# A change to a kernel

A Trainium2 kernel in Tile for eight cores. Each change is traced through the code before it is run; then its result is given, and at the end why.

## The inputs

From the reference program:

~~~python
D_MODEL = 1024
BATCH = 1
SEQ = 256
DEPTH = 2
N_HEADS = 16
HEAD_DIM = D_MODEL // N_HEADS
MOBA_BLOCK = 256
MOBA_TOPK = 3
Q_CHUNK = 32
ROPE_THETA = 10000.0
RWKV_HEAD = 64
RWKV_HEADS = D_MODEL // RWKV_HEAD
DECAY_LORA = 64
AAA_LORA = 64
GATE_LORA = 128
LNX_EPS = 64e-5
D_FF = ((8 * D_MODEL // 3 + 127) // 128) * 128
CONV_WIDTH = 3
N_MIXERS = 2
N_ATTN_LAYERS = (DEPTH + N_MIXERS - 1) // N_MIXERS
N_RWKV_LAYERS = DEPTH // N_MIXERS
RMS_EPS = 1e-6
kernel_name = 'moba_rwkv7_convffn_hybrid'
_first_inputs = setup_float32
_narrow_inputs = setup_float32
~~~

The reference program's inputs, by name, type and shape, before any split over the cores:

~~~text
x: bfloat16 [1, 256, 1024]
norm_mix: bfloat16 [2, 1024]
norm_ffn: bfloat16 [2, 1024]
norm_final: bfloat16 [1024]
attn_w_qkv: bfloat16 [1, 1024, 3072]
attn_w_o: bfloat16 [1, 1024, 1024]
rwkv_mu: bfloat16 [1, 6, 1024]
rwkv_w_rkv: bfloat16 [1, 3, 1024, 1024]
rwkv_w0: bfloat16 [1, 1024]
rwkv_w1: bfloat16 [1, 1024, 64]
rwkv_w2: bfloat16 [1, 64, 1024]
rwkv_a0: bfloat16 [1, 1024]
rwkv_a1: bfloat16 [1, 1024, 64]
rwkv_a2: bfloat16 [1, 64, 1024]
rwkv_g1: bfloat16 [1, 1024, 128]
rwkv_g2: bfloat16 [1, 128, 1024]
rwkv_k_k: bfloat16 [1, 1024]
rwkv_k_a: bfloat16 [1, 1024]
rwkv_r_k: bfloat16 [1, 16, 64]
rwkv_lnx_w: bfloat16 [1, 1024]
rwkv_lnx_b: bfloat16 [1, 1024]
rwkv_w_o: bfloat16 [1, 1024, 1024]
ffn_w_gate: bfloat16 [2, 1024, 2816]
ffn_w_up: bfloat16 [2, 1024, 2816]
ffn_conv_w: bfloat16 [2, 3, 2816]
ffn_conv_b: bfloat16 [2, 2816]
ffn_w_down: bfloat16 [2, 2816, 1024]
~~~

## The kernel

This version passes the check below. Parts that the changes do not touch are left out, as marked.

~~~python
import contextlib
import itertools
import math
import ml_dtypes
import numpy as np
import concourse.bass as bass
from concourse import mybir
BF = mybir.dt.bfloat16
F32 = mybir.dt.float32
HF = mybir.dt.float16
I32 = mybir.dt.int32
ALU = mybir.AluOpType
ACTF = mybir.ActivationFunctionType
AX = mybir.AxisListType
CORES = ("core_a", "core_b", "hbm")
S, D, FL = 256, 1024, 352
KT = 8
MT = ((0, 128), (128, 128), (256, 96))
HS = 64.0
XS = 16.0
KAPPA = math.exp(-0.5)
def input_shard_spec():
# ... lines 23 to 50 left out
    eye = np.eye(128, dtype=np.float32)
    i, j = p[:, None], p[None, :]
    causal = np.where(j > i, np.float32(-1e30), np.float32(0.0))
    same64 = (i // 64) == (j // 64)
# ... lines 55 to 68 left out
def kernel(tc, ins, outs):
    nc = tc.nc
    out = outs[0]
    V, A, G, T = nc.vector, nc.scalar, nc.gpsimd, nc.tensor
    cb_np, cnames, rope_np = _constants()
    with tc.sbuf_pool(name="w", bufs=1) as W, tc.psum_pool(name="ps", bufs=8) as PS:
        _body(tc, nc, ins, out, W, PS, V, A, G, T, cb_np, cnames, rope_np)
def _body(tc, nc, ins, out, W, PS, V, A, G, T, cb_np, cnames, rope_np):
    stack = contextlib.ExitStack()
    pools = [W]
    def phase(name):
        stack.close()
        pools[0] = stack.enter_context(tc.sbuf_pool(name=name, bufs=1, reuse_waits="tile"))
    def sb(name, shape, dt=BF, tag=None):
        return pools[0].tile(list(shape), dt, name=name, tag=tag or name)
    def wsb(name, shape, dt=BF, tag=None):
        return W.tile(list(shape), dt, name=name, tag=tag or name)
    def ps(name, dt=F32):
        return PS.tile([128, 512 if dt == F32 else 1024], dt, name=name, tag="ps")
    def mm(o, l, r, start=True, stop=True):
        return T.matmul(o, l, r, start=start, stop=stop)
    def act(o, i, f=ACTF.Copy, **k):
        return A.activation(o, i, f, **k)
    groups = [list(range(8))]
# ... lines 93 to 107 left out
    C = {n: cbt[:, k, :] for k, n in enumerate(cnames)}
    eye = eyeb[:]
# ... lines 110 to 117 left out
    def load_qkv(n):
        nc.sync.dma_start(
            out=wqkv[:, n, :, :],
            in_=ins["attn_w_qkv"][0, :, bass.ds(pid128 + n * D, 128)].rearrange("(j p) c -> p j c", p=128))
# ... lines 122 to 127 left out
    wo = [wsb("wo0", [128, KT, 128]), wsb("wo1", [128, KT, 128])]
# ... lines 129 to 135 left out
    def ld(out, in_, after=None):
        i = nc.sync.dma_start(out=out, in_=in_)
        if after is not None:
            tc.add_manual_dep(i.ins, after.ins.name,
                              mybir.DependencyInfo(mybir.DependencyClass.Sync, mybir.DependencyReason.DATA),
                              reason="pace the loads")
    def load_cb(after=None):
        ld(cbt[:], cb_d[:, 256:].rearrange("p (n c) -> p n c", c=128), after)
    def load_gu(l, after=None):
        ld(wg[l][:], ins["ffn_w_gate"][l, :, :].rearrange("(j p) c -> p j c", p=128), after)
        ld(wu[l][:], ins["ffn_w_up"][l, :, :].rearrange("(j p) c -> p j c", p=128), after)
    def load_down(l, after=None, ms=(0, 1, 2)):
        dv = ins["ffn_w_down"][l, :, :].rearrange("(r f) c -> f r c", r=8)
        for m in ms:
            o, w = MT[m]
            ld(wd[l][0:w, :, m, :], dv[o:o + w, :, :], after)
    def load_rkv(ns, after=None):
        for n in ns:
            c = (256, 128, 384)[n]
            ld(wall[:, :, c:c + 128], ins["rwkv_w_rkv"][0, n, :, :].rearrange("(j p) c -> p j c", p=128), after)
    def load_lora(after=None):
        for nme, c, n in (("rwkv_w1", 0, 64), ("rwkv_a1", 64, 64)):
            ld(wall[:, :, c:c + n], ins[nme][0, :, :].rearrange("(j p) c -> p j c", p=128), after)
    def load_g1(after=None):
        ld(wall[:, :, 512:640], ins["rwkv_g1"][0, :, :].rearrange("(j p) c -> p j c", p=128), after)
    def load_wo1(after=None):
        ld(wo[1][:], ins["rwkv_w_o"][0, :, :].rearrange("(j p) c -> p j c", p=128), after)
        ld(gfin[:], ins["norm_final"][bass.ds(pid128, 128)].partition_broadcast(128), after)
    vec = wsb("vec", [96, 128])
    vec2 = wsb("vec2", [8, FL])
# ... lines 166 to 168 left out
    NR = {}
    row = 0
    def vrow(name, ap, n):
        nonlocal row
        nc.gpsimd.dma_start(out=vec[row:row + n, :], in_=ap)
        NR[name] = row
        row += n
# ... lines 176 to 182 left out
    ld(xs[:], ins["x"][0, :, bass.ds(pid128, 128)].rearrange("(i p) c -> p i c", p=128))
    ld(wo[0][:], ins["attn_w_o"][0, :, :].rearrange("(j p) c -> p j c", p=128))
    ld(gv[0:1, :], ins["norm_ffn"][0:1, bass.ds(pid128, 128)])
    ld(gv[1:2, :], ins["norm_mix"][1:2, bass.ds(pid128, 128)])
    ld(gv[2:3, :], ins["norm_ffn"][1:2, bass.ds(pid128, 128)])
    load_lora()
    def load_mix(after):
        load_down(0, after, (1, 2))
        load_rkv((1,), after)
        load_cb(after)
        ld(l2[0:64, :], ins["rwkv_w2"][0, :, :], after)
        ld(l2[64:128, :], ins["rwkv_a2"][0, :, :], after)
        ld(g2[:], ins["rwkv_g2"][0, :, :], after)
        load_rkv((0,), after)
    e_attn = wsb("e_attn", [128, 2, 8, 128], HF)
    e_h = [wsb(f"e_h{k}", [128, 2, 8, 128], HF) for k in range(3)]
    e_ss = [wsb(f"e_ss{k}", [8, S]) for k in range(3)]
    e_act = [[wsb(f"e_act{l}_{m}", [128, 8, S], HF) for m in range(3)] for l in range(2)]
    e_z = wsb("e_z", [128, 2, 8, 128], HF)
    e_fin = wsb("e_fin", [128, 2, 8, 65], F32)
    shared = [e_attn, e_fin, e_z] + e_h + e_ss + e_act[0] + e_act[1]
    with tc.collective(replica_groups=groups, shared_outs=[t[:] for t in shared], sems=21) as cc:
        sems = list(cc.sems)
        stack2 = contextlib.ExitStack()
        stack2.enter_context(tc.manual_schedule(
            engines={mybir.EngineType.PE, mybir.EngineType.Activation, mybir.EngineType.DVE, mybir.EngineType.Pool}))
        def send(dst, src, pat):
            s = sems.pop(0)
            inc = cc.remote_dma_broadcast_einops(dst, src, remote_sem=s, repeat=pat)
            cc.wait_inc(s, inc, acquire=[dst])
        def ag(dst, src):
            send(dst, src, "R p f -> S p R f")
# ... lines 215 to 218 left out
        V.memset(cst[:, 3:4], math.log(HS))
        def rsqrt(o, i, eps, scale=1.0, post=None):
            act(o, i, ACTF.Ln, scale=scale, bias=cst[:, eps:eps + 1])
            if post is None:
                act(o, o, ACTF.Exp, scale=-0.5)
            else:
                act(o, o, ACTF.Exp, scale=-0.5, bias=post)
        A.preload_act_table_set("natural_log_exp_and_others")
        wcount = itertools.count()
        zt = wsb("zt", [128, S], HF)
        V.memset(zt[:], 0.0)
        def warm(n, w=S):
            p = ps(f"warm{next(wcount)}")
            return [mm(p[:, 0:w], zt[:, 0:128], zt[:, 0:w]) for _ in range(n)]
        warm(10)
        V.memset(zc[:, 0, :], 0.0)
        ones = wsb("ones", [8, 128])
        V.memset(ones[:], 1.0)
        onesd = wsb("onesd", [128, 1])
        V.memset(onesd[:], 1.0 / D)
        nmt = ps("nmt", BF)
        T.transpose(nmt[:, 0:8], nmr[:], eyeb[0:8, 0:8])
        nm0 = wsb("nm0", [128, 8], F32)
        V.tensor_scalar(out=nm0[:], in0=nmt[:, 0:8], scalar1=1.0 / XS, scalar2=None, op0=ALU.mult)
        V.tensor_copy(eyef[:], eyeb[:])
        V.tensor_copy(eyeh[:], eyeb[:])
        gsel = wsb("gsel", [128, 3], F32)
        vc = wsb("vc", [128, 96], F32)
        vc2 = wsb("vc2", [128, 24], F32)
        def columns():
            vt = ps("vt", BF)
            T.transpose(vt[:, 0:96], vec[:], eye[0:96, 0:96])
            V.tensor_copy(vc[:], vt[:, 0:96])
            vt2 = ps("vt2", BF)
            for m, (o, w) in enumerate(MT):
                T.transpose(vt2[0:w, 8 * m:8 * m + 8], vec2[:, o:o + w], eye[0:8, 0:8])
            V.tensor_copy(vc2[:, 0:16], vt2[:, 0:16])
            V.tensor_copy(vc2[0:96, 16:24], vt2[0:96, 16:24])
            pgv = ps("pgv", BF)
            T.transpose(pgv[:, 0:4], gv[:], eye[0:4, 0:4])
            V.tensor_scalar(out=gsel[:], in0=pgv[:, 0:3], scalar1=1.0 / HS, scalar2=None, op0=ALU.mult)
        def col(name, k=0, n=1, p=128):
            return vc[0:p, NR[name] + k:NR[name] + k + n]
# ... lines 262 to 269 left out
        def turn(i):
            for k in range(KT):
                T.transpose(x3[2 if i == 1 and k > 4 else i][:, k, :], x_sb[:, i, k * 128:(k + 1) * 128], eyeb[:])
        def xin(i, k, n):
            V.tensor_tensor(out=xT[:, k:k + n, i * 128:(i + 1) * 128], in0=x3[i][:, k:k + n, :],
                            in1=nm0[:, k:k + n].unsqueeze(2).to_broadcast([128, n, 128]), op=ALU.mult)
        def rotate(n):
            V.tensor_copy(wrot[:, n, :, :].rearrange("p k (h x f) -> p (k h) x f", h=2, x=2),
                          wqkv[:, n, :, :].rearrange("p k (h x f) -> p (k h) x f", h=2, x=2)[:, :, ::-1, :])
# ... lines 279 to 299 left out
        def qmm(p, w, i):
            for k in range(KT):
                mm(p[:, 128 * i:128 * i + 128], w[:, k, :], xT[:, k, 128 * i:128 * i + 128],
                   i == 0 and k == 0, i == 1 and k == KT - 1)
        def roped(n):
            sc_ = 0.125 if n == 0 else 1.0
            V.scalar_tensor_tensor(out=rt1[:, n, :], in0=pq[n][:, 0:S], scalar=sc_, in1=rpr[:, 0, :], op0=ALU.mult, op1=ALU.mult)
            V.scalar_tensor_tensor(out=rt2[:, n, :], in0=prt[n][:, 0:S], scalar=sc_, in1=rpr[:, 1, :], op0=ALU.mult, op1=ALU.mult)
            V.tensor_tensor(out=qr[:, n, :], in0=rt1[:, n, :], in1=rt2[:, n, :], op=ALU.add)
# ... lines 309 to 342 left out
        def rowmax(n):
            w = 128 * (n // 2 + 1)
            V.tensor_reduce(out=nmx[:, n:n + 1], in_=sc[n][:, 0:w], axis=AX.X, op=ALU.max, negate=True)
            pr[n] = sb(f"pr{n}", [128, w], HF)
            act(pr[n][:], sc[n][:, 0:w], ACTF.Exp, bias=nmx[:, n:n + 1], accum_out=sm[:, n:n + 1])
        def diag(n, eng=V):
            V.reciprocal(rsm[:, n:n + 1], sm[:, n:n + 1])
            dgn[n] = sb(f"dgn{n}", [128, 128], HF)
            eng.tensor_scalar(out=dgn[n][:], in0=eyeh[:], scalar1=rsm[:, n:n + 1], scalar2=1.0, op0=ALU.mult, op1=ALU.mult)
        pt = [ps("pt0"), ps("pt10"), ps("pt11")]
        pT = [sb("pT0", [128, 2, 128], HF), sb("pT1", [128, 2, 2, 128], HF)]
# ... lines 354 to 360 left out
        rowmax(3)
        warm(8)
        for h in range(2):
            mm(pt[0][:, 128 * h:128 * h + 128], pr[h][:], dgn[h][:])
        V.tensor_copy(pT[0][:], pt[0][:, 0:S].rearrange("p (h t) -> p h t", h=2))
        diag(2)
        warm(3)
        for h in range(2):
            hp = slice(64 * h, 64 * h + 64)
            mm(po[0][hp, 0:128], vv[:, 0, hp], pT[0][:, h, :])
        act(aT[:, 0, :], po[0][:, 0:128])
        ag(e_attn[:, 0], aT[:, 0, :])
        diag(3)
        for h in range(2):
# ... lines 375 to 377 left out
            if h == 0:
                act(pT[1][:, h], src)
                warm(1)
            else:
                V.tensor_copy(pT[1][:, h], src)
                load_down(0, j, (0,))
                warm(2)
        for h in range(2):
            hp = slice(64 * h, 64 * h + 64)
            mm(po[1][hp, 0:128], vv[:, 0, hp], pT[1][:, h, 0, :], True, False)
            mm(po[1][hp, 0:128], vv[:, 1, hp], pT[1][:, h, 1, :], False, True)
        V.tensor_copy(aT[:, 1, :], po[1][:, 0:128])
        ag(e_attn[:, 1], aT[:, 1, :])
        columns()
        hf = [wsb(f"hf{k}", [128, S], F32) for k in range(3)]
        def emit_h(k, ph, gcol, halves=None):
            hb = wsb(f"hb{k}", [128, 2, 128], HF, tag="hb")
            sq = wsb(f"sq{k}", [128, 2, 128], tag="sq")
            for i in range(2):
                if halves is not None:
                    halves(i)
                act(hb[:, i, :], ph[i][:, 0:128], ACTF.Copy, scale=gcol)
                ag(e_h[k][:, i], hb[:, i, :])
                act(sq[:, i, :], ph[i][:, 0:128], ACTF.Square)
                V.tensor_copy(hf[k][:, 128 * i:128 * i + 128], ph[i][:, 0:128])
            warm(4)
            pss = ps(f"pss{k}")
            mm(pss[0:1, 0:S], onesd[:], sq[:].rearrange("p i t -> p (i t)"))
            ssb = wsb(f"ssb{k}", [1, S], tag="ssb")
            V.tensor_copy(ssb[:], pss[0:1, 0:S])
            send(e_ss[k][:], ssb[:], "R p f -> S (R p) f")
        def rstd(k):
            prs = ps(f"prs{k}")
            mm(prs[:, 0:S], ones[:], e_ss[k][:])
            r = wsb(f"rstd{k}", [128, S], F32)
            rsqrt(r[:], prs[:, 0:S], 0, post=cst[:, 3:4])
            return r
        dgs = {}
        def conv_taps(l):
            dgs[l] = wsb(f"dgs{l}", [128, 3, 3, 128])
            for m, (o, w) in enumerate(MT):
                for c in range(3):
                    V.tensor_scalar(out=dgs[l][0:w, m, c, 0:w], in0=eye[0:w, 0:w],
                                    scalar1=vc2[0:w, 8 * m + 3 * l + c:8 * m + 3 * l + c + 1], scalar2=None, op0=ALU.mult)
        def ffn(l, resid, down, hook=None):
            eh, hk = e_h[2 * l], 2 * l
            pg, pu, sl, gs = {}, {}, {}, {}
            r = None
            def part(p, wt, m, i):
                o, w = MT[m]
                for k in range(KT):
                    j = mm(p[0:w, 128 * i:128 * i + 128], wt[:, k, o:o + w], eh[:, i, k, :],
                           i == 0 and k == 0, i == 1 and k == KT - 1)
                return j
            def whole(p, wt, m):
                o, w = MT[m]
                for k in range(KT):
                    mm(p[0:w, 0:S].rearrange("p (i t) -> p i t", i=2), wt[:, k, o:o + w], eh[:, :, k, :], k == 0, k == KT - 1)
            def gate_out(m):
                o, w = MT[m]
                gs[m] = wsb(f"gs{l}{m}", [128, S + 2], HF, tag=f"gs{m}")
                V.memset(gs[m][:, 0:2], 0.0)
                V.tensor_tensor(out=gs[m][0:w, 2:S + 2], in0=pg[m][0:w, 0:S], in1=r[0:w, :], op=ALU.mult)
            def conv(m):
                o, w = MT[m]
                pc = ps(f"pc{l}{m}")
                for c in range(3):
                    mm(pc[0:w, 0:S], dgs[l][0:w, m, c, 0:w], gs[m][0:w, c:c + S], c == 0, c == 2)
                s0 = wsb(f"s0{l}{m}", [128, S], HF if m == 0 else F32, tag=f"s0{m}")
                act(s0[0:w, :], pc[0:w, 0:S], ACTF.Silu, bias=vc2[0:w, 8 * m + 6 + l:8 * m + 7 + l])
                if m == 0:
                    sl[m] = s0
                else:
                    sl[m] = wsb(f"sl{l}{m}", [128, S], F32, tag=f"sl{m}")
                    V.tensor_tensor(out=sl[m][0:w, :], in0=s0[0:w, :], in1=r[0:w, :], op=ALU.mult)
            def fin(m, src):
                o, w = MT[m]
                ab = wsb(f"ab{l}{m}", [128, S], HF, tag=f"ab{m}")
                V.tensor_tensor(out=ab[0:w, :], in0=src[0:w, 0:S], in1=sl[m][0:w, :], op=ALU.mult)
                ag(e_act[l][m][0:w, :, :], ab[0:w, :])
# ... lines 458 to 462 left out
            part(pg[0], wg[l], 0, 1)
            A.preload_act_table_set("silu_and_others")
            part(pu[0], wu[l], 0, 1)
            gate_out(0)
# ... lines 467 to 481 left out
            whole(pu[2], wu[l], 2)
            A.preload_act_table_set("natural_log_exp_and_others")
            fin(2, pu[2])
            resid()
            for m in range(2):
                for c in range(8):
                    for i in range(2):
                        j = down(m, c, MT[m][1], i)
                    if m == 0 and c == 0 and hook is not None:
                        hook(j)
        wA = wall
        wB = wsb("wB", [128, KT, 640])
        BLK = {"k": (128, 128, 2), "w": (0, 64, 1), "a": (64, 64, 4), "r": (256, 128, 0), "g": (512, 128, 5), "v": (384, 128, 3)}
        def prep_mul(eng, b, k):
            c, n, mu = BLK[b]
            o, i, sc_ = wB[:, k, c:c + n], wall[:, k, c:c + n], col("mu", 8 * mu + k)
            if eng is A:
                act(o, i, ACTF.Copy, scale=sc_)
            elif eng is G:
                G.tensor_scalar(out=o, in0=i, scalar1=sc_, scalar2=1.0, op0=ALU.mult, op1=ALU.mult)
            else:
                V.tensor_scalar(out=o, in0=i, scalar1=sc_, scalar2=None, op0=ALU.mult)
        def prep_sub(b, eng=V):
            c, n, mu = BLK[b]
            eng.tensor_tensor(out=wA[:, :, c:c + n], in0=wall[:, :, c:c + n], in1=wB[:, :, c:c + n], op=ALU.subtract)
        def prep_block(b):
            for k in range(KT):
                prep_mul(V, b, k)
            prep_sub(b)
        hv = wsb("hv", [128, 4], F32)
        V.tensor_scalar(out=hv[:, 0:1], in0=col("rwkv_w0"), scalar1=0.5, scalar2=None, op0=ALU.mult)
        V.tensor_scalar(out=hv[:, 1:2], in0=col("rwkv_a0"), scalar1=0.5, scalar2=None, op0=ALU.mult)
        V.tensor_scalar(out=hv[:, 2:3], in0=col("rwkv_k_a"), scalar1=0.5, scalar2=None, op0=ALU.mult)
        V.tensor_scalar(out=hv[:, 3:4], in0=col("rwkv_k_a"), scalar1=-0.5, scalar2=1.0, op0=ALU.mult, op1=ALU.add)
        lnb2 = wsb("lnb2", [128, S], F32)
        G.tensor_copy(lnb2[:], col("rwkv_lnx_b").to_broadcast([128, S]))
        conv_taps(0)
        ph = [ps("ph00"), ps("ph01")]
        for i in range(2):
            mm(ph[i][:, 0:128], xs[:, i, :], eye, True, False)
        warm(8)
        def wo_part(l, ph, e):
            def run(i):
                for r in range(8):
                    j = mm(ph[i][:, 0:128], wo[l][:, r, :], e[:, i, r, :], False, r == 7)
                if l == 0 and i == 1:
                    load_mix(j)
            return run
        emit_h(0, ph, gsel[:, 0:1], wo_part(0, ph, e_attn))
        conv_taps(1)
        prep_block("w")
        prep_block("a")
        ph1 = [ps("ph10"), ps("ph11")]
        def resid0():
            for i in range(2):
                mm(ph1[i][:, 0:128], eyef[:], hf[0][:, 128 * i:128 * i + 128], True, False)
        def down0(m, c, w, i):
            return mm(ph1[i][:, 0:128], wd[0][0:w, c, m, :], e_act[0][m][0:w, c, 128 * i:128 * i + 128],
                      False, m == 2 and c == 7)
        def last0(i):
            for c in range(8):
                down0(2, c, MT[2][1], i)
        ffn(0, resid0, down0, load_g1)
        for k in range(KT):
            prep_mul(A, "r", k)
        prep_block("k")
        emit_h(1, ph1, gsel[:, 1:2], last0)
        j = warm(9)[4]
        load_rkv((2,), j)
        load_wo1(j)
        load_gu(1, j)
        load_down(1, j)
        phase("rwkv")
        HP = (slice(0, 64), slice(64, 128))
        NC4 = range(4)
        def ch(ap):
            return ap.rearrange("p (c t) -> p c t", c=4)
        def bc4(m):
            return m.unsqueeze(1).to_broadcast([128, 4, 64])
        cs = sb("cs", [128, S + 1], F32)
        V.memset(cs[:, 0:1], 0.0)
        xn = sb("xn", [128, KT, S + 1], HF)
        V.memset(xn[:, :, 0:1], 0.0)
        prep_sub("r")
        for k in range(KT):
            prep_mul(A, "g", k)
        e1 = e_h[1]
        pk = ps("pk")
        def halves(p):
            return p.rearrange("p (i t) -> p i t", i=2)
        def raw_k(i):
            for k in range(KT):
                for a, w in ((0, wB), (256, wA)):
                    mm(pk[:, a + 128 * i:a + 128 * i + 128], w[:, k, 128:256], e1[:, i, k, :],
                       i == 0 and k == 0 and a == 0, i == 1 and k == KT - 1 and a == 256)
        def raw_l(p, k):
            mm(halves(p[:, 0:S]), wB[:, k, 0:128], e1[:, :, k, :], k == 0, False)
            mm(halves(p[:, S:2 * S]), wA[:, k, 0:128], e1[:, :, k, :], False, k == KT - 1)
        mixk, mixl = sb("mixk", [128, 2 * S + 1], HF), sb("mixl", [128, 2 * S + 1], HF)
        V.memset(mixk[:, 0:1], 0.0)
        V.memset(mixl[:, 0:1], 0.0)
        def mixed(dst, t, p):
            V.tensor_tensor(out=t[:, 1:2 * S + 1].rearrange("p (a t) -> p a t", a=2), in0=p[:, :].rearrange("p (a t) -> p a t", a=2),
                            in1=r1[:].unsqueeze(1).to_broadcast([128, 2, S]), op=ALU.mult)
            V.tensor_tensor(out=dst[:], in0=t[:, 0:S], in1=t[:, S + 1:2 * S + 1], op=ALU.add)
        def pmm(p, c, k):
            mm(p, wA[:, k, c:c + 128], xn[:, k, 1:S + 1], k == 0, False)
            return mm(p, wB[:, k, c:c + 128], xn[:, k, 0:S], False, k == KT - 1)
        def proj(name, c, between={}):
            p = ps(name)[:, 0:S]
            for k in range(KT):
                if k in between:
                    between[k]()
                pmm(p, c, k)
            return p
        raw_k(0)
        r1 = rstd(1)
        raw_k(1)
        prep_sub("g")
        kr = sb("kr", [128, S], HF)
        mixed(kr, mixk, pk)
        ksq = sb("ksq", [128, S])
        act(ksq[:], kr[:], ACTF.Square, scale=col("rwkv_k_k"))
        for k in range(KT):
            eng = G if k % 3 == 2 else V
            eng.tensor_tensor(out=halves(xn[:, k, 1:S + 1]), in0=e1[:, :, k, :], in1=halves(r1[:]), op=ALU.mult)
            if k == 1:
                pn = ps("pn")
                yy = sb("yy", [128, 4], F32)
                pl = ps("pl")
                for q in range(KT):
                    if q == 6:
                        for i in range(2):
                            mm(pn[:, 2 * i:2 * i + 2], ksq[:, 128 * i:128 * i + 128], C["same64"][:, 0:128:64])
                    raw_l(pl, q)
                V.tensor_scalar(out=yy[:], in0=pn[:, 0:4], scalar1=1e-24, scalar2=None, op0=ALU.max)
                act(yy[:], yy[:], ACTF.Ln)
                act(yy[:], yy[:], ACTF.Exp, scale=-0.5)
        A.preload_act_table_set("exp_and_others")
        rnb = sb("rnb", [128, 4, 64], F32)
        G.tensor_copy(rnb[:], yy[:].unsqueeze(2).to_broadcast([128, 4, 64]))
        lsum, lo = sb("lsum", [128, S], HF), sb("lo", [64, S], HF)
        mixed(lsum, mixl, pl)
        act(lo[:], lsum[0:64, :], ACTF.Tanh)
        for k in range(3):
            prep_mul(A, "v", k)
        pwa = ps("pwa")
        pal = ps("pal")
        prn = ps("prn")
        def loras():
            mm(pwa[:, 0:S], l2[0:64, :], lo[:])
            mm(pal[:, 0:S], l2[64:128, :], lsum[64:128, :])
        def rnorm():
            for i in range(2):
                mm(prn[:, 128 * i:128 * i + 128], rnb[:, 2 * i:2 * i + 2, :].rearrange("p h k -> p (h k)"), eyef[:])
        pr_ = proj("pr", 256, {4: rnorm, 6: loras})
        kk = sb("kk", [128, S], F32)
        V.scalar_tensor_tensor(out=kk[:], in0=kr[:], scalar=col("rwkv_k_k"), in1=prn[:, 0:S], op0=ALU.mult, op1=ALU.mult)
        th = sb("th", [128, 2, S], F32)
        act(th[:, 0, :], pwa[:, 0:S], ACTF.Tanh, scale=0.5, bias=hv[:, 0:1])
        act(th[:, 1, :], pal[:, 0:S], ACTF.Tanh, scale=0.5, bias=hv[:, 1:2])
        for k in range(3, KT):
            prep_mul(V if k % 2 else A, "v", k)
        prep_sub("v", G)
        V.tensor_tensor_scan(out=cs[:, 1:S + 1], data0=onesf[:], data1=th[:, 0, :], initial=0.0, op0=ALU.add, op1=ALU.add)
        csm = sb("csm", [128, 4, 65], F32)
        mid = cs[:, 32:S:64].unsqueeze(2)
        V.tensor_tensor(out=csm[:, :, 0:64], in0=ch(cs[:, 0:S]), in1=mid.to_broadcast([128, 4, 64]), op=ALU.subtract)
        V.tensor_tensor(out=csm[:, :, 64:65], in0=cs[:, 64:S + 1:64].unsqueeze(2), in1=mid, op=ALU.subtract)
        dc = sb("dc", [128, 3], F32)
        V.tensor_tensor(out=dc[:], in0=cs[:, 96:S:64], in1=cs[:, 32:192:64], op=ALU.subtract)
        ee = sb("ee", [128, 4, 65], F32)
        ei = sb("ei", [128, 4, 64], F32)
        act(ei[:], csm[:, :, 1:65], ACTF.Exp, scale=0.5 * KAPPA)
        act(ee[:], csm[:], ACTF.Exp, scale=-0.5 * KAPPA)
        fst = sb("fst", [128, 3], F32)
        act(fst[:], dc[:], ACTF.Exp, scale=-0.5 * KAPPA)
        kf = sb("kf", [128, S], F32)
        G.tensor_scalar(out=kf[:], in0=th[:, 1, :], scalar1=hv[:, 2:3], scalar2=hv[:, 3:4], op0=ALU.mult, op1=ALU.add)
        pv = proj("pv_", 384)
        bb = sb("bb", [128, S], F32)
        V.scalar_tensor_tensor(out=bb[:], in0=th[:, 1, :], scalar=1.0, in1=kk[:], op0=ALU.add, op1=ALU.mult)
        bt = sb("bt", [128, 4, 64])
        V.scalar_tensor_tensor(out=bt[:], in0=ch(bb[:]), scalar=0.5, in1=ei[:], op0=ALU.mult, op1=ALU.mult)
        AR = sb("AR", [128, 4, 2, 64])
        V.scalar_tensor_tensor(out=AR[:, :, 0, :], in0=ch(kk[:]), scalar=-1.0, in1=ee[:, :, 0:64], op0=ALU.mult, op1=ALU.mult)
        k2 = sb("k2", [128, S], F32)
        G.tensor_tensor(out=k2[:], in0=kr[:], in1=kf[:], op=ALU.mult)
        kt = sb("kt", [128, 4, 64])
        G.tensor_tensor(out=kt[:], in0=ch(k2[:]), in1=ei[:], op=ALU.mult)
        V.tensor_tensor(out=AR[:, :, 1, :], in0=ch(pr_), in1=ee[:, :, 1:65], op=ALU.mult)
        vT = sb("vT", [128, S], HF)
        act(vT[:], pv)
        def bmm(o, L, R, start=True, stop=True, cs_=NC4):
            for c in cs_:
                for h in HP:
                    mm(o(h, c), L[h, c, :], R[h, c, :], start is True or (start == 0 and c == cs_[0]),
                       stop is True or (stop == 0 and c == cs_[-1]))
        def bank(name):
            p = ps(name)
            return p, (lambda h, c: p[h, 64 * c:64 * c + 64])
        def pk4(name, dt=HF):
            return sb(name, [128, 4, 64], dt)
        def wide(p):
            return p[:, :].rearrange("p (c a t) -> p c a t", c=4, a=2)
        def flat(a):
            return a.rearrange("p c t -> p (c t)")
        def step(name, dst, L, R, eng, add=None):
            p, f = bank(name)
            if add is not None:
                mm(p[:, 0:S], eye, flat(add[:]), True, False)
            bmm(f, L, R, True if add is None else None, True if add is None else 0)
            if eng == "A":
                act(flat(dst[:]), p[:, 0:S])
            else:
                V.tensor_copy(flat(dst[:]), p[:, 0:S])
        gA, fA = bank("gA")
        bmm(fA, AR[:, :, 0, :], bt)
        gAT, fAT = bank("gAT")
        bmm(fAT, bt, AR[:, :, 0, :])
        pgl = ps("pgl")[:, 0:S]
        def gproj(*ks):
            for k in ks:
                pmm(pgl, 512, k)
        AT, A0, AO, RB, E1 = pk4("AT"), pk4("A0"), pk4("AO"), pk4("RB"), pk4("E1")
        MK = sb("MK", [128, 4, 2, 64], HF)
        A2, A2t, A4, A4t, A8 = pk4("A2"), pk4("A2t"), pk4("A4"), pk4("A4t"), pk4("A8")
        E2, E4, DD, NN, NT, N2T = pk4("E2"), pk4("E4"), pk4("DD"), pk4("NN"), pk4("NT"), pk4("N2T")
        Z0, Z1, Z2, Z3 = pk4("Z0"), pk4("Z1"), pk4("Z2"), pk4("Z3")
        W1, W2, W3 = pk4("W1", BF), pk4("W2", BF), pk4("W3", BF)
        Vc = pk4("Vc")
        gproj(0, 1)
        V.tensor_tensor(out=A0[:], in0=ch(gA[:, 0:S]), in1=bc4(C["l16"][:, 0:64]), op=ALU.mult)
        V.tensor_tensor(out=AT[:], in0=ch(gAT[:, 0:S]), in1=bc4(C["u16"][:, 0:64]), op=ALU.mult)
        G.tensor_tensor(out=E1[:], in0=AT[:], in1=bc4(C["eye64"][:, 0:64]), op=ALU.add)
        ptr = ps("ptr", BF)
        for n, src in enumerate((AR[:, :, 0, :], bt)):
            for c in range(4 if n == 0 else 3):
                for h in HP:
                    q = (0, 4)[n] + c
                    T.transpose(ptr[h, 64 * q:64 * q + 64], src[h, c, :], eye[h, h])
        step("pA2", A2, AT, A0, "V")
        step("pA2t", A2t, A0, AT, "A")
        for c in range(3):
            for h in HP:
                T.transpose(ptr[h, 64 * (7 + c):64 * (7 + c) + 64], kt[h, c, :], eye[h, h])
        gK, _ = bank("gK")
        for c in NC4:
            for h in HP:
                mm(gK[h, 128 * c:128 * c + 128], kt[h, c, :], AR[h, c, :, :].rearrange("p a t -> p (a t)"))
        V.tensor_tensor(out=AO[:], in0=ch(gA[:, 0:S]), in1=bc4(C["lo16"][:, 0:64]), op=ALU.mult)
        gproj(2)
        pvt, fvt = bank("pvt")
        for c in NC4:
            for h in HP:
                mm(fvt(h, c), vT[h, 64 * c:64 * c + 64], C["cen"][h, 0:64])
        step("pA4", A4, A2t, A2, "V")
        step("pA4t", A4t, A2, A2t, "A")
        step("pE2", E2, A2, E1, "A", add=E1)
        V.tensor_tensor(out=MK[:, :, 0, :], in0=wide(gK)[:, :, 0, :], in1=bc4(C2["mk"][:, 0, :]), op=ALU.mult)
        gproj(3, 4)
        step("pA8", A8, A4t, A4, "A")
        gproj(5)
        step("pE4", E4, A4, E2, "V", add=E2)
        tok = sb("tok", [128, 10, 64])
        act(Vc[:], ch(pvt[:, 0:S]))
        gR, fR = bank("gR")
        bmm(fR, bt, AR[:, :, 1, :])
        Bk, Kk = tok[:, 4:7, :], tok[:, 7:10, :]
        gproj(6, 7)
        bp = sb("bp", [128, S], HF)
        V.scalar_tensor_tensor(out=bp[:], in0=pr_, scalar=col("rwkv_r_k"), in1=k2[:], op0=ALU.mult, op1=ALU.mult)
        step("pDD", DD, A8, E4, "V", add=E4)
        act(tok[:].rearrange("p a b -> p (a b)"), ptr[:, 0:640])
        step("pZ0", Z0, MK[:, :, 0, :], Vc, "A")
        gl = sb("gl", [128, S], F32)
        glb = sb("glb", [128, S], HF)
        V.tensor_tensor(out=MK[:, :, 1, :], in0=wide(gK)[:, :, 1, :], in1=bc4(C2["mk"][:, 1, :]), op=ALU.mult)
        step("pNT", NT, AO, DD, "V")
        step("pNN", NN, DD, AO, "A")
        step("pW1", W1, DD, tok[:, 0:4, :], "A")
        step("pZ1", Z1, DD, Z0, "V")
        act(gl[:], pgl, ACTF.Tanh, scale=0.5)
        G.tensor_scalar(out=glb[:], in0=gl[:], scalar1=0.5, scalar2=0.5, op0=ALU.mult, op1=ALU.add)
        pbo = ps("pbo")
        mm(pbo[:, 0:S], C["same64"], bp[:])
        warm(2)
        step("pN2T", N2T, NN, NT, "V")
        step("pW2", W2, NT, W1, "A", add=W1)
        A.preload_act_table_set("natural_log_exp_and_others")
        step("pZ2", Z2, NT, Z1, "V", add=Z1)
        V.tensor_tensor(out=RB[:], in0=ch(gR[:, 0:S]), in1=bc4(C["uin"][:, 0:64]), op=ALU.mult)
        warm(1)
        step("pW3", W3, N2T, W2, "V", add=W2)
        pS = [ps(f"pS{c}") for c in range(3)]
        for c in range(3):
            for h in HP:
                mm(pS[c][h, 0:64], Kk[h, c, :], Vc[h, c, :], True, False)
        step("pZ3", Z3, N2T, Z2, "A", add=Z2)
        bon = sb("bon", [128, S], F32)
        V.tensor_tensor(out=bon[:], in0=pbo[:, 0:S], in1=vT[:], op=ALU.mult)
        G.tensor_tensor(out=bon[:], in0=bon[:], in1=lnb2[:], op=ALU.add)
        pgt = ps("pgt")
        gt = sb("gt", [128, S], F32)
        bg = sb("bg", [128, S], F32)
        pph = ps("pph")
        mm(pph[:, 0:128], eye, C2["eye64r"], True, False)
        for c in (1, 2):
            for h in HP:
                mm(pph[h, 64 * c - 64:64 * c], W3[h, c, :], Bk[h, c, :], False, c == 2)
        Ph = sb("Ph", [128, 2, 64])
        act(flat(Ph[:]), pph[:, 0:128])
        S1 = [pk4(f"S{c}", BF)[:, 0, :] for c in range(1, 4)]
        for c in range(3):
            for h in HP:
                mm(pS[c][h, 0:64], Bk[h, c, :], Z3[h, c, :], False, c == 0)
            if c == 0:
                V.tensor_scalar(out=S1[0], in0=pS[0][:, 0:64], scalar1=fst[:, 0:1], scalar2=None, op0=ALU.mult)
        pQ, fQ = bank("pQ")
        mm(ch(pQ[:, 0:S]), eye, AR[:, :, 1, :], True, False)
        bmm(fQ, W3, RB, None, 0, cs_=(1, 2, 3))
        Q = pk4("Q", BF)
        act(Q[:, 1:4, :], ch(pQ[:, 0:S])[:, 1:4, :])
        mm(pgt[:, 0:S], g2[:], glb[:])
        z = sb("z", [128, 2, 128], HF)
        pya = [ps("py0"), ps("py1")]
        def fy(h, c):
            return pya[c // 2][h, 64 * (c % 2):64 * (c % 2) + 64]
        for i in range(2):
            cc2 = (2 * i, 2 * i + 1)
            bmm(fy, Vc, MK[:, :, 1, :], 0, None, cs_=cc2)
            bmm(fy, Z3, RB, None, None, cs_=cc2)
        def state(c):
            for h in HP:
                mm(pS[c][h, 0:64], Ph[h, c - 1, :], S1[c - 1][h, :], False, True)
            V.tensor_scalar(out=S1[c], in0=pS[c][:, 0:64], scalar1=fst[:, c:c + 1], scalar2=None, op0=ALU.mult)
        def readout(c):
            for h in HP:
                mm(fy(h, c), S1[c - 1][h, :], Q[h, c, :], False, c % 2 == 1)
        ysq, rv, yw = sb("ysq", [128, 2, 128]), sb("rv", [128, 2, 128], F32), sb("yw", [128, 2, 128], F32)
        pva = [ps("pva0"), ps("pva1")]
        def norm_sq(i):
            act(ysq[:, i, :], pya[i][:, 0:128], ACTF.Square)
            mm(pva[i][:, 0:128], C["same64"], ysq[:, i, :])
        def norm_in(i):
            V.scalar_tensor_tensor(out=yw[:, i, :], in0=pya[i][:, 0:128], scalar=col("rwkv_lnx_w"),
                                   in1=gt[:, 128 * i:128 * i + 128], op0=ALU.mult, op1=ALU.mult)
        def norm_out(i):
            rsqrt(rv[:, i, :], pva[i][:, 0:128], 1, scale=1.0 / 64)
            V.tensor_tensor(out=yw[:, i, :], in0=yw[:, i, :], in1=rv[:, i, :], op=ALU.mult)
            V.tensor_tensor(out=z[:, i, :], in0=yw[:, i, :], in1=bg[:, 128 * i:128 * i + 128], op=ALU.add)
            ag(e_z[:, i], z[:, i, :])
        state(1)
        readout(1)
        act(gt[:], pgt[:, 0:S])
        G.tensor_tensor(out=bg[:], in0=bon[:], in1=gt[:], op=ALU.mult)
        warm(2)
        state(2)
        readout(2)
        norm_sq(0)
        readout(3)
        norm_in(0)
        norm_out(0)
        norm_sq(1)
        norm_in(1)
        norm_out(1)
        ph2 = [ps("ph20"), ps("ph21")]
        for i in range(2):
            mm(ph2[i][:, 0:128], eyef[:], hf[1][:, 128 * i:128 * i + 128], True, False)
        warm(4)
        emit_h(2, ph2, gsel[:, 2:3], wo_part(1, ph2, e_z))
        pf = [ps("pf0"), ps("pf1")]
        def resid1():
            for i in range(2):
                mm(pf[i][:, 0:128], hf[2][:, i * 128:(i + 1) * 128], eyef[:], True, False)
        def down1(m, c, w, i):
            mm(pf[i][:, 0:128], e_act[1][m][0:w, c, i * 128:(i + 1) * 128], wd[1][0:w, c, m, :], False, m == 2 and c == 7)
        ffn(1, resid1, down1)
        fb = wsb("fb", [128, 2, 65], F32)
        fj = wsb("fj", [128, 128])
        for i in range(2):
            for c in range(8):
                down1(2, c, MT[2][1], i)
            V.tensor_tensor(out=fb[:, i, 0:64].bitcast(BF), in0=pf[i][:, 0:128], in1=gfin[:], op=ALU.mult)
            act(fj[:], pf[i][:, 0:128], ACTF.Square, accum_out=fb[:, i, 64:65])
            send(e_fin[:, i], fb[:, i, :], "R p f -> S p R f")
        fss = wsb("fss", [128, 2], F32)
        ob = wsb("ob", [128, 2, D])
        for i in range(2):
            V.tensor_reduce(out=fss[:, i:i + 1], in_=e_fin[:, i, :, 64:65], axis=AX.XY, op=ALU.add)
            rsqrt(fss[:, i:i + 1], fss[:, i:i + 1], 0, scale=1.0 / D)
            V.tensor_scalar(out=ob[:, i, :].rearrange("p (r f) -> p r f", r=8), in0=e_fin[:, i, :, 0:64].bitcast(BF),
                            scalar1=fss[:, i:i + 1], scalar2=None, op0=ALU.mult)
# ... lines 875 to 878 left out
~~~

## The check

Each version is built for the chip and then run in the instruction-level simulator with its race detector on. The run must end, and the outputs must be finite and agree with the reference within bounds. A version can fail by a data race, a semaphore race, a deadlock, NaN or inf, wrong values, a read of memory that it has not written, or a refusal by the build. The simulator fills memory that was never written with NaN and refuses most reads of bytes that still belong to an earlier tile. Tile gives a tile its slot at its first write; tiles of one tag take their slots in the order in which the code first writes them, while other ready work may be reordered; a deadlock over slots is found when the kernel is built. The race detector takes semaphore waits and drains, with what follows from them, as order. Queue order serves between TensorE's matmuls and transposes, except in the row-tile case below; on another engine it does not order a compute instruction's write after an earlier compute instruction's read, whatever the distance. It also counts as data races, when nothing orders them, two engines on one PSUM bank and 32-partition quadrant, reads included; two matmuls from different row tiles of one tiling mode into one bank and quadrant; and two Pool instructions in which different Q7 cores both read or both write the same 16 partitions, the cores being counted from each operand's start partition. A wait on an engine's compute instruction covers its earlier compute instructions. Most reads of SBUF or PSUM bytes last written under another tensor's name are refused, padding included.

## Change 1, to the kernel above

~~~diff
--- before.py
+++ after.py
@@ -194,6 +194,7 @@
         ld(l2[64:128, :], ins["rwkv_a2"][0, :, :], after)
         ld(g2[:], ins["rwkv_g2"][0, :, :], after)
         load_rkv((0,), after)
+        load_g1(after)
     e_attn = wsb("e_attn", [128, 2, 8, 128], HF)
     e_h = [wsb(f"e_h{k}", [128, 2, 8, 128], HF) for k in range(3)]
     e_ss = [wsb(f"e_ss{k}", [8, S]) for k in range(3)]
@@ -402,10 +403,11 @@
                 V.tensor_copy(hf[k][:, 128 * i:128 * i + 128], ph[i][:, 0:128])
             warm(4)
             pss = ps(f"pss{k}")
-            mm(pss[0:1, 0:S], onesd[:], sq[:].rearrange("p i t -> p (i t)"))
+            j = mm(pss[0:1, 0:S], onesd[:], sq[:].rearrange("p i t -> p (i t)"))
             ssb = wsb(f"ssb{k}", [1, S], tag="ssb")
             V.tensor_copy(ssb[:], pss[0:1, 0:S])
             send(e_ss[k][:], ssb[:], "R p f -> S (R p) f")
+            return j
         def rstd(k):
             prs = ps(f"prs{k}")
             mm(prs[:, 0:S], ones[:], e_ss[k][:])
@@ -523,11 +525,9 @@
         def wo_part(l, ph, e):
             def run(i):
                 for r in range(8):
-                    j = mm(ph[i][:, 0:128], wo[l][:, r, :], e[:, i, r, :], False, r == 7)
-                if l == 0 and i == 1:
-                    load_mix(j)
+                    mm(ph[i][:, 0:128], wo[l][:, r, :], e[:, i, r, :], False, r == 7)
             return run
-        emit_h(0, ph, gsel[:, 0:1], wo_part(0, ph, e_attn))
+        load_mix(emit_h(0, ph, gsel[:, 0:1], wo_part(0, ph, e_attn)))
         conv_taps(1)
         prep_block("w")
         prep_block("a")
@@ -541,13 +541,13 @@
         def last0(i):
             for c in range(8):
                 down0(2, c, MT[2][1], i)
-        ffn(0, resid0, down0, load_g1)
+        ffn(0, resid0, down0, lambda j: load_rkv((2,), j))
         for k in range(KT):
             prep_mul(A, "r", k)
         prep_block("k")
-        emit_h(1, ph1, gsel[:, 1:2], last0)
-        j = warm(9)[4]
-        load_rkv((2,), j)
+        for k in range(KT):
+            prep_mul(V, "g", k)
+        j = emit_h(1, ph1, gsel[:, 1:2], last0)
         load_wo1(j)
         load_gu(1, j)
         load_down(1, j)
@@ -563,8 +563,9 @@
         xn = sb("xn", [128, KT, S + 1], HF)
         V.memset(xn[:, :, 0:1], 0.0)
         prep_sub("r")
+        prep_sub("g")
         for k in range(KT):
-            prep_mul(A, "g", k)
+            prep_mul(G if k % 4 == 3 else A, "v", k)
         e1 = e_h[1]
         pk = ps("pk")
         def halves(p):
@@ -597,34 +598,35 @@
         raw_k(0)
         r1 = rstd(1)
         raw_k(1)
-        prep_sub("g")
+        prep_sub("v")
         kr = sb("kr", [128, S], HF)
         mixed(kr, mixk, pk)
         ksq = sb("ksq", [128, S])
         act(ksq[:], kr[:], ACTF.Square, scale=col("rwkv_k_k"))
+        def xnorm(eng, *ks):
+            for k in ks:
+                eng.tensor_tensor(out=halves(xn[:, k, 1:S + 1]), in0=e1[:, :, k, :], in1=halves(r1[:]), op=ALU.mult)
+        xnorm(G, 2, 5, 7)
+        xnorm(V, 0, 1)
+        pn = ps("pn")
+        yy = sb("yy", [128, 4], F32)
+        pl = ps("pl")
         for k in range(KT):
-            eng = G if k % 3 == 2 else V
-            eng.tensor_tensor(out=halves(xn[:, k, 1:S + 1]), in0=e1[:, :, k, :], in1=halves(r1[:]), op=ALU.mult)
-            if k == 1:
-                pn = ps("pn")
-                yy = sb("yy", [128, 4], F32)
-                pl = ps("pl")
-                for q in range(KT):
-                    if q == 6:
-                        for i in range(2):
-                            mm(pn[:, 2 * i:2 * i + 2], ksq[:, 128 * i:128 * i + 128], C["same64"][:, 0:128:64])
-                    raw_l(pl, q)
-                V.tensor_scalar(out=yy[:], in0=pn[:, 0:4], scalar1=1e-24, scalar2=None, op0=ALU.max)
-                act(yy[:], yy[:], ACTF.Ln)
-                act(yy[:], yy[:], ACTF.Exp, scale=-0.5)
+            if k == 6:
+                for i in range(2):
+                    mm(pn[:, 2 * i:2 * i + 2], ksq[:, 128 * i:128 * i + 128], C["same64"][:, 0:128:64])
+            raw_l(pl, k)
+        V.tensor_scalar(out=yy[:], in0=pn[:, 0:4], scalar1=1e-24, scalar2=None, op0=ALU.max)
+        act(yy[:], yy[:], ACTF.Ln)
+        act(yy[:], yy[:], ACTF.Exp, scale=-0.5)
+        xnorm(V, 3)
         A.preload_act_table_set("exp_and_others")
         rnb = sb("rnb", [128, 4, 64], F32)
         G.tensor_copy(rnb[:], yy[:].unsqueeze(2).to_broadcast([128, 4, 64]))
         lsum, lo = sb("lsum", [128, S], HF), sb("lo", [64, S], HF)
         mixed(lsum, mixl, pl)
         act(lo[:], lsum[0:64, :], ACTF.Tanh)
-        for k in range(3):
-            prep_mul(A, "v", k)
+        xnorm(V, 4)
         pwa = ps("pwa")
         pal = ps("pal")
         prn = ps("prn")
@@ -637,12 +639,10 @@
         pr_ = proj("pr", 256, {4: rnorm, 6: loras})
         kk = sb("kk", [128, S], F32)
         V.scalar_tensor_tensor(out=kk[:], in0=kr[:], scalar=col("rwkv_k_k"), in1=prn[:, 0:S], op0=ALU.mult, op1=ALU.mult)
+        xnorm(V, 6)
         th = sb("th", [128, 2, S], F32)
         act(th[:, 0, :], pwa[:, 0:S], ACTF.Tanh, scale=0.5, bias=hv[:, 0:1])
         act(th[:, 1, :], pal[:, 0:S], ACTF.Tanh, scale=0.5, bias=hv[:, 1:2])
-        for k in range(3, KT):
-            prep_mul(V if k % 2 else A, "v", k)
-        prep_sub("v", G)
         V.tensor_tensor_scan(out=cs[:, 1:S + 1], data0=onesf[:], data1=th[:, 0, :], initial=0.0, op0=ALU.add, op1=ALU.add)
         csm = sb("csm", [128, 4, 65], F32)
         mid = cs[:, 32:S:64].unsqueeze(2)
@@ -730,7 +730,6 @@
             for h in HP:
                 mm(gK[h, 128 * c:128 * c + 128], kt[h, c, :], AR[h, c, :, :].rearrange("p a t -> p (a t)"))
         V.tensor_tensor(out=AO[:], in0=ch(gA[:, 0:S]), in1=bc4(C["lo16"][:, 0:64]), op=ALU.mult)
-        gproj(2)
         pvt, fvt = bank("pvt")
         for c in NC4:
             for h in HP:
@@ -739,21 +738,20 @@
         step("pA4t", A4t, A2, A2t, "A")
         step("pE2", E2, A2, E1, "A", add=E1)
         V.tensor_tensor(out=MK[:, :, 0, :], in0=wide(gK)[:, :, 0, :], in1=bc4(C2["mk"][:, 0, :]), op=ALU.mult)
-        gproj(3, 4)
         step("pA8", A8, A4t, A4, "A")
-        gproj(5)
         step("pE4", E4, A4, E2, "V", add=E2)
         tok = sb("tok", [128, 10, 64])
         act(Vc[:], ch(pvt[:, 0:S]))
-        gR, fR = bank("gR")
-        bmm(fR, bt, AR[:, :, 1, :])
         Bk, Kk = tok[:, 4:7, :], tok[:, 7:10, :]
-        gproj(6, 7)
+        gproj(2, 3)
         bp = sb("bp", [128, S], HF)
         V.scalar_tensor_tensor(out=bp[:], in0=pr_, scalar=col("rwkv_r_k"), in1=k2[:], op0=ALU.mult, op1=ALU.mult)
         step("pDD", DD, A8, E4, "V", add=E4)
         act(tok[:].rearrange("p a b -> p (a b)"), ptr[:, 0:640])
         step("pZ0", Z0, MK[:, :, 0, :], Vc, "A")
+        gR, fR = bank("gR")
+        bmm(fR, bt, AR[:, :, 1, :])
+        gproj(4)
         gl = sb("gl", [128, S], F32)
         glb = sb("glb", [128, S], HF)
         V.tensor_tensor(out=MK[:, :, 1, :], in0=wide(gK)[:, :, 1, :], in1=bc4(C2["mk"][:, 1, :]), op=ALU.mult)
@@ -761,23 +759,23 @@
         step("pNN", NN, DD, AO, "A")
         step("pW1", W1, DD, tok[:, 0:4, :], "A")
         step("pZ1", Z1, DD, Z0, "V")
+        gproj(5, 6)
+        pbo = ps("pbo")
+        mm(pbo[:, 0:S], C["same64"], bp[:])
+        step("pN2T", N2T, NN, NT, "V")
+        gproj(7)
+        step("pW2", W2, NT, W1, "A", add=W1)
         act(gl[:], pgl, ACTF.Tanh, scale=0.5)
         G.tensor_scalar(out=glb[:], in0=gl[:], scalar1=0.5, scalar2=0.5, op0=ALU.mult, op1=ALU.add)
-        pbo = ps("pbo")
-        mm(pbo[:, 0:S], C["same64"], bp[:])
-        warm(2)
-        step("pN2T", N2T, NN, NT, "V")
-        step("pW2", W2, NT, W1, "A", add=W1)
-        A.preload_act_table_set("natural_log_exp_and_others")
         step("pZ2", Z2, NT, Z1, "V", add=Z1)
         V.tensor_tensor(out=RB[:], in0=ch(gR[:, 0:S]), in1=bc4(C["uin"][:, 0:64]), op=ALU.mult)
         warm(1)
-        step("pW3", W3, N2T, W2, "V", add=W2)
+        step("pW3", W3, N2T, W2, "A", add=W2)
         pS = [ps(f"pS{c}") for c in range(3)]
         for c in range(3):
             for h in HP:
                 mm(pS[c][h, 0:64], Kk[h, c, :], Vc[h, c, :], True, False)
-        step("pZ3", Z3, N2T, Z2, "A", add=Z2)
+        step("pZ3", Z3, N2T, Z2, "V", add=Z2)
         bon = sb("bon", [128, S], F32)
         V.tensor_tensor(out=bon[:], in0=pbo[:, 0:S], in1=vT[:], op=ALU.mult)
         G.tensor_tensor(out=bon[:], in0=bon[:], in1=lnb2[:], op=ALU.add)
@@ -791,6 +789,7 @@
                 mm(pph[h, 64 * c - 64:64 * c], W3[h, c, :], Bk[h, c, :], False, c == 2)
         Ph = sb("Ph", [128, 2, 64])
         act(flat(Ph[:]), pph[:, 0:128])
+        A.preload_act_table_set("natural_log_exp_and_others")
         S1 = [pk4(f"S{c}", BF)[:, 0, :] for c in range(1, 4)]
         for c in range(3):
             for h in HP:
@@ -801,7 +800,7 @@
         mm(ch(pQ[:, 0:S]), eye, AR[:, :, 1, :], True, False)
         bmm(fQ, W3, RB, None, 0, cs_=(1, 2, 3))
         Q = pk4("Q", BF)
-        act(Q[:, 1:4, :], ch(pQ[:, 0:S])[:, 1:4, :])
+        V.tensor_copy(Q[:, 1:4, :], ch(pQ[:, 0:S])[:, 1:4, :])
         mm(pgt[:, 0:S], g2[:], glb[:])
         z = sb("z", [128, 2, 128], HF)
         pya = [ps("py0"), ps("py1")]
@@ -833,12 +832,12 @@
             ag(e_z[:, i], z[:, i, :])
         state(1)
         readout(1)
-        act(gt[:], pgt[:, 0:S])
-        G.tensor_tensor(out=bg[:], in0=bon[:], in1=gt[:], op=ALU.mult)
         warm(2)
         state(2)
         readout(2)
         norm_sq(0)
+        act(gt[:], pgt[:, 0:S])
+        G.tensor_tensor(out=bg[:], in0=bon[:], in1=gt[:], op=ALU.mult)
         readout(3)
         norm_in(0)
         norm_out(0)
~~~

### Trace

1. The hunks, in diff order.
 - `load_mix` gains `load_g1(after)`: `wall[:, :, 512:640]`.
 - `emit_h` returns `j`, the `pss` matmul.
 - `wo_part` no longer calls `load_mix`; it is now called with the result of `emit_h(0, ...)`.
 - The `ffn(0)` hook becomes `load_rkv((2,), j)`: `wall[:, :, 384:512]`. `prep_mul(V, "g", k)` moves before `emit_h(1)`; `warm(9)` goes; the layer-1 loads are paced by `pss1`.
 - Phase start: `prep_sub("g")`, then the "v" multiplies on Pool (k = 3, 7) and ScalarE (the rest); `prep_sub("v")` on VectorE after `raw_k(1)`.
 - The `xn` loop becomes `xnorm` calls: G 2, 5, 7; V 0, 1; V 3; V 4; V 6. `raw_l` and `pn` leave the loop.
 - The late "v" preparation is removed.
 - `gproj` and `gR` move; `pbo` moves up; `warm(2)` goes; the table preload moves after `Ph`; `pW3`, `pZ3` and `Q` change engine.
 - The copy to `gt` and the product `bg` move after `norm_sq(0)`.

2. Loads. Does pacing by `pss` form a cycle? `pss0` needs `onesd` and `sq`, hence `ph` and the arrived `e_attn`. The old pacing matmul also consumed `e_attn`. None of the loads in `load_mix` feeds `sq`: their first printed consumers are `wd[0]` in `down0`, `wall` in later `prep_mul` calls, `cbt`, `l2` and `g2` in the rwkv phase. `prep_block("w")` and `prep_block("a")` use `load_lora`, issued long before. The hook receives `j = down(m, c, MT[m][1], i)`, and `down0` returns its matmul. No cycle appears here. Some lines of `ffn` are left out, but the hook call is printed.

3. "g" and "v" preparation. `prep_mul(V, "g", k)` reads `wall[:, k, 512:640]`, written by `load_g1`, traced earlier. It writes `wB[:, k, 512:640]`; `prep_sub("g")` follows all eight. The "v" multiplies read columns 384:512, loaded by the hook during `ffn(0)`, and run before `prep_sub("v")`, which overwrites `wall` in place through `wA`. `proj("pv_", 384)` comes after both. The Pool form passes `scalar2=1.0` with SBUF operands only, so it is legal. Pool k = 3 and k = 7 write different columns, and both start at partition 0, so each Q7 core keeps its own 16 partitions. These places close.

4. `xn`. The only other write is `V.memset(xn[:, :, 0:1], 0.0)`, which fills column 0 of each k. Columns 1 to 256 of slice k come from `xnorm` alone:
 `eng.tensor_tensor(out=halves(xn[:, k, 1:S + 1]), ...)`.
 In trace order the calls before the first projection are `xnorm(G, 2, 5, 7)`, `xnorm(V, 0, 1)`, `xnorm(V, 3)` and `xnorm(V, 4)`. That covers {0, 1, 2, 3, 4, 5, 7}: seven of eight slices.

5. Does `pr_ = proj("pr", 256, {4: rnorm, 6: loras})` read slice 6? By hand:
 - k = 0: `pmm(p, 256, 0)` reads `xn[:, 0, 1:257]` and `xn[:, 0, 0:256]`; written.
 - k = 4: `rnorm()` first, then `xn[:, 4, ...]`; written by the call just above.
 - k = 5: slice 5; written by Pool.
 - k = 6: `loras()` first, then `mm(p, wA[:, 6, 256:384], xn[:, 6, 1:257], False, False)` and `mm(p, wB[:, 6, 256:384], xn[:, 6, 0:256], False, False)`. Only column 0 of slice 6 has been written.
 - k = 7: slice 7; written by Pool.
 `xnorm(V, 6)` stands two statements later, after `kk`, and so after the matmuls that read its result.

6. Could the schedule still run that write first? Dependencies follow the access history in trace order. At the k = 6 matmul the only earlier writer of slice 6 is the memset, so that is all it waits for. When `xnorm(V, 6)` is traced, it overlaps an earlier read, so it is a write after a read and is made to wait for the matmul. TensorE issues in code order under `manual_schedule`. The late write therefore lands after the read on every schedule, and no race arises, since the edge orders the pair the wrong way round.

7. What do those bytes hold? `xn` is allocated by `sb("xn", [128, KT, S + 1], HF)` in the pool opened by `phase("rwkv")`, which closes the previous phase pool and may take over its bytes. Slice 6 thus holds either bytes last written under another tile's name, which the simulator refuses to read, or bytes never written, which it fills with NaN. Either is a read of memory this version has not written, hit at the projection of `pr`. Which one depends on addresses that the printed lines do not give.

8. Remaining places: PSUM slots. Live tiles are counted here as those written with a reader still to come, plus a `warm` tile while it is written. At `pE4`: `pr`, `pgl`, `ptr`, `gK`, `pvt` and `pE4`, six of eight. After `bp` `pr` is free, after `tok` `ptr`, and after the second `MK` product `gK`. At `pN2T`: `pgl`, `gR`, `pbo` and `pN2T`, four. At `pZ3`: `pbo`, `pS0` to `pS2` and `pZ3`, five. With `pgt` held longer, the set around `py1` is `pS1`, `pS2`, `pgt`, `py0`, `py1`, and the next `warm` makes six. No slot deadlock.

9. `gR` is written before its reader `RB`; `gproj(7)` precedes `act(gl[:], pgl, ...)`; `glb` precedes `mm(pgt[:, 0:S], g2[:], glb[:])`. `gt` is written before `norm_in(0)` and `bg` before `norm_out(0)`. The preload of the logarithm set now follows the last `Tanh` (`gl`) and precedes `norm_out`'s `Ln`. `Q` on VectorE reads PSUM as its one tensor input and writes bf16 to SBUF, which the Trainium skill's PSUM page permits. These close.

10. Weighing. The moved loads, the slots and the engine swaps close. Slice 6 of `xn` does not: the k = 6 matmuls of `pr` come before the only write of columns 1 to 256, on every schedule. Forecast: the simulator stops at, or objects to, a read of `xn[:, 6, 1:257]` before it is written. A NaN travelling on from it is the second possibility.

Verdict before the run: it reads memory that it has not written, or goes out of bounds (chance of passing: 3 in 100).

### Result

The version read memory that it had not written, or went out of bounds.

~~~text
concourse.bass_interp.WorkerFailure: Worker process crashed during simulation: 1 (exit code 1), 2 (exit code 1), 3 (exit code 1), 4 (exit code 1), 5 (exit code 1), 6 (exit code 1), 7 (exit code 1), 8 (exit code 1)
Worker 1 raised RuntimeError: Attempt to read data for sbuf tensor xn_804 (id: 108) accessed memory that's potentially conflicting with
- wqkv_116 (line 83, id: 13)
(The other workers' errors are in this exception's `raised`, and on stderr.)
~~~

## Trying a fix

Step 5 found this fault: `xn_804` (id 108) is the tile whose slice 6 `proj("pr", ...)` reads before `xnorm(V, 6)`; `wqkv_116` (line 83, id 13) is step 7's earlier owner. Slice 6 must be written before `proj`; joining it to `xnorm(V, 4)` keeps VectorE.

~~~diff
--- before.py
+++ after.py
@@ -627,5 +627,5 @@
         mixed(lsum, mixl, pl)
         act(lo[:], lsum[0:64, :], ACTF.Tanh)
-        xnorm(V, 4)
+        xnorm(V, 4, 6)
         pwa = ps("pwa")
         pal = ps("pal")
@@ -640,5 +640,4 @@
         kk = sb("kk", [128, S], F32)
         V.scalar_tensor_tensor(out=kk[:], in0=kr[:], scalar=col("rwkv_k_k"), in1=prn[:, 0:S], op0=ALU.mult, op1=ALU.mult)
-        xnorm(V, 6)
         th = sb("th", [128, 2, S], F32)
         act(th[:, 0, :], pwa[:, 0:S], ACTF.Tanh, scale=0.5, bias=hv[:, 0:1])
~~~

All eight slices of `xn` are now written before the first projection, so the k = 6 matmuls wait for that write. The moved call needs only `e1` and `r1`, so it adds no cycle and no PSUM tile. The `gproj` calls still cover 0 to 7 before `gl`, and "g" and "v" each get eight multiplies. What remains is a second fault in the regrouped second half, never reached before; that seems unlikely. Chance of passing: 90 in 100.

The patched version passed the check.

The pass confirms the cause: with slice 6 written ahead of `proj`, the refused read is gone, and nothing in the regrouped second half fails the check. The patch cures the fault and adds only the order that the read needs. "Before `proj`" is stricter than the need: a call made through `between` at k = 6 would also stand ahead of the read (not run). The patch gives up the late place of that multiply, behind `kk`; the rest of the change stands, though no hunk was tested alone. The patched version was not run on a chip.

## Why change 1 failed

The rule comes from the check: most reads of bytes last written under another tensor's name are refused, the k = 6 matmul's here among them. A write traced later cannot supply them, since it must follow the read. The old loop protected this place by writing all eight slices before `pr`.

A chip would compute wrong values too (not run): the projection would multiply leftover bytes in place of slice 6, and `pr_` feeds `AR` and `bp`.

The trace in hindsight. The forecast was right, and by the right cause. Steps 4 and 5 decided it, and the patched version bears them out. The message settles step 7's open choice: the bytes belonged to another tensor. Line 83 is the `pools[0].tile` call in `sb`, which fits a tile of the phase pool that `phase("rwkv")` closed; the allocation of `wqkv` itself is left out.

Step 5, "two statements later": the call is the third statement after `proj`, behind the `kk` allocation and its product.

Step 8, "the next `warm` makes six": `state(1)` reads `pS1` for the last time before `warm(2)`, leaving `pS2`, `pgt`, `py0`, `py1` and the warm tile, five.

Step 2 rested partly on left-out lines of `ffn`.

To carry over. When a loop that fills a tile slice by slice is split into separate calls spread among other work, find for each read of a slice the write of that slice that stands before it in the code, and check that none is missing.
